# A change to a kernel

A Trainium2 kernel in raw Bass. Each change is traced through the code before it is run; then its result is given, and at the end why.

## The inputs

From the reference program:

~~~python
D_MODEL = 1024
BATCH = 1
SEQ = 256
DEPTH = 1
PLE_DIM = 256
D_POOL = 512
POOL_WINDOWS = (2, 4, 8, 16)
N_POOL_GROUPS = len(POOL_WINDOWS)
POOL_GROUP = D_POOL // N_POOL_GROUPS
D_ATTN = D_MODEL - D_POOL
N_HEADS = 8
HEAD_DIM = D_ATTN // N_HEADS
MOBA_BLOCK = 256
MOBA_TOPK = 3
Q_CHUNK = 32
NUM_BUCKETS = 32
MAX_DISTANCE = 128
D_FF = 2816
CONV_WIDTH = 3
EPS = 1e-6
D_IN = D_POOL + 3 * D_ATTN
DEPTH_2 = 2
N_MEM = 256
N_MIXERS = 3
HEAD_DIM_2 = 64
MIX_HEADS = 12
MIX_WIDTH = MIX_HEADS * HEAD_DIM_2
XA_HEADS = 4
XA_WIDTH = XA_HEADS * HEAD_DIM_2
OUT_IN = MIX_WIDTH + XA_WIDTH
ROPE_THETA = 500000.0
ROT_DIM = HEAD_DIM_2 // 4
LN_EPS = 1e-5
RMS_EPS = 1e-6
DEEPNORM_ALPHA = (2.0 * DEPTH_2) ** 0.25
DEEPNORM_BETA = (8.0 * DEPTH_2) ** -0.25
NSA_KV_HEADS = 4
NSA_GROUP = MIX_HEADS // NSA_KV_HEADS
NSA_KV_WIDTH = NSA_KV_HEADS * HEAD_DIM_2
CMP_LEN = 32
CMP_STRIDE = 16
CMP_HIDDEN = 128
SEL_BLOCK = 64
SEL_TOPK = 16
WINDOW = 512
NSA_QBLOCK = 32
MLA_Q_RANK = 256
def setup_inputs(seed=0):
    out = dict(first_inputs(seed))
    for name, value in second_inputs(seed + 1).items():
        if name != "x":
            out[name + "_2"] = value
    return out
def setup_inputs(seed=0):
    import zlib
    import numpy as np
    out = dict(_drawn_inputs(seed))
    spreads = {}
    factors = {'conv_b': 3.584,
     'nsa_cmp_pe_2': 6.227,
     'mla_q_norm_2': 8.0,
     'mla_kv_norm_2': 8.0,
     'moe_b_grp_2': 6.314,
     'moe_b_exp_2': 8.0}
    for name, (base, spread) in spreads.items():
        noise = np.random.default_rng([zlib.crc32(name.encode()), seed]).standard_normal(out[name].shape)
        drawn = base * np.exp(spread * noise) if base else spread * noise
        out[name] = __import__('jax').numpy.asarray(drawn.astype(out[name].dtype))
    for name, factor in factors.items():
        out[name] = (out[name] * factor).astype(out[name].dtype)
    return out
~~~

## The kernel

This version passes the check below. Parts that the changes do not touch are left out, as marked.

~~~python
from contextlib import ExitStack
import numpy as np
import concourse.bass as bass
from concourse import mybir
F32 = mybir.dt.float32
F32R = mybir.dt.float32r
I32 = mybir.dt.int32
ALU = mybir.AluOpType
ACT = mybir.ActivationFunctionType
AX = mybir.AxisListType
T, D = 256, 1024
KC = 8
# ... lines 13 to 17 left out
LOGITS_AT = (0, 108)
# ... lines 19 to 22 left out
def two_pi_parts():
    parts, rest = [], 2.0 * np.pi
    for _ in range(4):
# ... lines 26 to 30 left out
def constants():
# ... lines 32 to 46 left out
    for g, w in enumerate((2, 4, 8, 16)):
# ... lines 48 to 60 left out
         1024.0 * ident - (p < np.arange(128)[None, :]).astype(np.float32), np.ones((128, 128), np.float32),
         np.broadcast_to(-np.arange(CAP, dtype=np.float32), (128, CAP)),
         p - np.broadcast_to(CAP * (np.arange(32) // 4 % 4), (128, 32))], axis=1), np.float32), onehot
C_ID, C_MASK, C_COK, C_INV, C_CNT, C_RANK, C_UP, C_ONE, C_IOTA, C_TOK = 0, 128, 384, 414, 438, 502, 506, 634, 762, 794
C_ALL = C_TOK + 32
BLOCKS = [("g", 0), ("u", 0)]
for _p in range(1, 8):
    BLOCKS += [("g", _p), ("d", _p - 1), ("u", _p)]
BLOCKS.append(("d", 7))
NEAR = 4
# ... lines 71 to 76 stand in the diff
        self.psum, self.full_sem, self.evac_sem = psum, full, evac
        self.fills, self.drains, self.at, self.turn, self.size = [0] * 8, [0] * 8, {}, 0, {}
        self.turn_side = 0
    def plan(self, stage, n, banks, own=True):
        self.size[stage] = n
        for i in range(n):
            b = banks[i % len(banks)]
            self.at[stage, i] = (b, self.fills[b], self.drains[b])
            self.fills[b] += own
            self.drains[b] += 1
    def work(self, stage, n, own=True):
# ... lines 88 to 92 left out
    def ap(self, stage, i):
        return self.psum[self.at[stage, i][0]]
    def free(self, stage, i):
        b, _, d = self.at[stage, i]
        return self.evac_sem[b], d
    def full(self, stage, i):
        b, f, _ = self.at[stage, i]
        return self.full_sem[b], f + 1
    def sem_full(self, stage, i):
        return self.full_sem[self.at[stage, i][0]]
    def sem_empty(self, stage, i):
        return self.evac_sem[self.at[stage, i][0]]
    def empty(self, stage, i):
        b, _, d = self.at[stage, i]
        return self.evac_sem[b], d + 1
    def all_empty(self, stage):
        last = {}
        for i in range(self.size[stage]):
            last[self.at[stage, i][0]] = self.empty(stage, i)
        return list(last.values())
class Own:
    def __init__(self, sem):
        self.sem, self.n = sem, 0
    def step(self, ins):
        self.n += 1
        ins.then_inc(self.sem, 1)
# ... lines 119 to 124 left out
def build(nc, ins, out, const, onehot, scratch):
    ctx = ExitStack()
    with ctx:
        def sb(name, shape, dt=F32):
            return ctx.enter_context(nc.sbuf_tensor(name, shape, dt))
        def sem(name):
            return ctx.enter_context(nc.semaphore(name))
        s_cst, s_mem, s_early, s_small, s_bias, s_p, s_out = (
            sem(f"s_{n}") for n in ("cst", "mem", "early", "small", "bias", "p", "out"))
        s_xin = [sem(f"s_xin{t}") for t in range(2)]
        s_w = [sem(f"s_w{i}") for i in range(3)]
        s_wh = [sem(f"s_wh{i}") for i in range(NHALF)]
        s_g = [sem(f"s_g{i}") for i in range(2)]
        s_cast, s_cut, s_pc = sem("s_cast"), sem("s_cut"), sem("s_pc")
        s_hi = sem("s_hi")
        s_act, s_dve = sem("s_act"), sem("s_dve")
        s_sq, s_ssq = sem("s_sq"), sem("s_ssq")
        s_var, s_rstd = sem("s_var"), sem("s_rstd")
        s_z = sem("s_z")
        s_x = [sem(f"s_x{t}") for t in range(2)]
        s_id = sem("s_id")
        s_gain = sem("s_gain")
        s_first = sem("s_first")
        s_relx, s_angle, s_trig = (
            sem(f"s_{n}") for n in ("relx", "angle", "trig"))
        s_mix = sem("s_mix")
        s_s, s_mx, s_ex, s_nm, s_pv = (sem(f"s_{n}") for n in ("s", "mx", "ex", "nm", "pv"))
        s_cv1, s_cv2, s_gl, s_h2h, s_h2 = (sem(f"s_{n}") for n in ("cv1", "cv2", "gl", "h2h", "h2"))
        s_rc = sem("s_rc")
        s_kcz, s_rope, s_sgt, s_kcr, s_cse, s_csx, s_pcn = (
            sem(f"s_{n}") for n in ("kcz", "rope", "sgt", "kcr", "cse", "csx", "pcn"))
        s_msq, s_mnorm, s_mrope, s_qr, s_kp = (sem(f"s_{n}") for n in ("msq", "mnorm", "mrope", "qr", "kp"))
        s_xh = sem("s_xh")
        s_ln, s_gp, s_r = sem("s_ln"), sem("s_gp"), sem("s_r")
        s_sel, s_gx, s_gw, s_gate, s_most, s_pos, s_join = (
            sem(f"s_{n}") for n in ("sel", "gx", "gw", "gate", "most", "pos", "join"))
        MOE = ("wf", "ga", "tf", "wb", "sc", "xa", "sl", "y0", "ht", "rs", "xb", "hm", "y1", "bb", "pl", "rh",
               "uf", "ua", "uv", "gp", "mo", "dn",
               "rl", "gv")
        s_m = [{n: sem(f"s_{n}{i}") for n in MOE} for i in range(2)]
        psum = [ctx.enter_context(nc.psum_tensor(f"ps{i}", [128, 512], F32)) for i in range(8)]
        B = Banks(psum, [sem(f"s_full{i}") for i in range(8)], [sem(f"s_evac{i}") for i in range(8)])
# ... lines 167 to 175 left out
        with ExitStack() as same:
            hTr, yTr = (same.enter_context(nc.sbuf_tensor(n, [128, KC, T], F32R)) for n in ("hTr", "yTr"))
# ... lines 178 to 197 left out
        with ExitStack() as same:
            hots = same.enter_context(nc.sbuf_tensor("hots", [128, 2, T], F32R))
# ... lines 200 to 238 left out
        sgm, pl = (ar(2 * D).rearrange("p (t d) -> p t d", t=2) for _ in range(2))
# ... lines 240 to 243 left out
        pc3 = [ar(180).rearrange("p (h n) -> p h n", h=12) for _ in range(2)]
# ... lines 245 to 261 left out
        y_parts = [yTr[:, 4 * i:4 * i + 4, :].rearrange("p c t -> p (c t)") for i in range(2)]
# ... lines 263 to 269 left out
        halves = [[spare[:, :], low_half[0]] + slot_half[0] + [low_half[1]] + late_half + once_half + slot_half[1] + last_half,
                  [spare[:, :]] + slot_half[0] + slot_half[1] + low_half + late_half + once_half + last_half]
        xT = ring[:, 3072:5120].rearrange("p (c t) -> p c t", c=KC)
        turned, middle = ring[:, 0:512], ring[:, 512:1024]
# ... lines 274 to 286 left out
        trq = [ar(64).rearrange("p (h d) -> p h d", h=4) for _ in range(4)]
# ... lines 288 to 300 left out
        mrs = [sm(12).rearrange("p (k n) -> p k n", k=3) for _ in range(4)]
# ... lines 302 to 308 left out
        gs, m1, m2, off = (sm(2) for _ in range(4))
# ... lines 310 to 327 left out
        slot_gate = sm(8)
# ... lines 329 to 347 left out
        units, piece, name_of = [], [], {}
        def unit(name, parts, m=0, n=0):
# ... lines 350 to 352 left out
            units.append(dict(parts=parts, parts_so_far=before + len(parts), pieces=(len(piece), len(piece) + n)))
            for j in range(n):
                piece.append((u, j, m))
# ... lines 356 to 411 left out
        def half_number(kind, p, ee, ab):
            return 4 * BLOCKS.index((kind, p)) + 2 * ab + ee
        def expert(p, ee):
            return 4 * (2 * (p % 2) + ee) + p // 2
        def half_source(i, n):
            (kind, p), ab, ee = BLOCKS[n // 4], n // 2 % 2, n % 2
            w = ins[{"g": "moe_w_gate_2", "u": "moe_w_up_2", "d": "moe_w_down_2"}[kind]][i, expert(p, ee)]
            if kind == "d" and p == 7:
                return w[:, ab * 512:(ab + 1) * 512].rearrange("(c p) n -> p c n", p=128)
            if kind == "d":
                return w[ab * 256:(ab + 1) * 256, :].rearrange("(p c) n -> p (c n)", c=2)
            return w[ab * 512:(ab + 1) * 512, :].rearrange("(j p c) n -> p j (c n)", p=128, c=NEAR)
# ... lines 424 to 428 left out
        def logit_block(i, k):
            at = (i * KC + k) * 20 - LOGITS_AT[i]
            return wge[:, :, :, :].rearrange("p i k n -> p (i k n)")[:, at:at + 128]
        def hidden_rows(p, f):
            if p == 7:
                return slice(f * 128, f * 128 + 128)
            return slice(f // 2 * 256 + f % 2, f // 2 * 256 + 256, 2)
# ... lines 436 to 441 left out
        def half_view(i, kind, p, ee, ab, many=False):
            n = half_number(kind, p, ee, ab)
            a = halves[i][[b for m, b, _ in many_loads[i] if m == n][-1] if many else home(i, n)]
            return a.rearrange("p (c n) -> p c n", n=1024 if kind == "d" and p < 7 else 512)
        def down_view(i, p, ee, f, hf, many=False):
            if p == 7:
                return half_view(i, "d", p, ee, hf, many)[:, f, :]
            return half_view(i, "d", p, ee, f // 2, many)[:, f % 2, hf * 512:hf * 512 + 512]
        def home(i, n):
            if n < NHALF:
                return FIRST[i][n]
            often = [h for h in FIRST[i] if h not in ONCE[i]]
            return often[(n - NHALF) % len(often)]
        def guests(i, h):
            return [n for n in range(96) if home(i, n) == h]
        def half_before(i, n):
            return max(m for m in guests(i, home(i, n)) if m < n)
        def many_order(i):
            at_h = {n: FIRST[i][n] for n in range(NHALF)}
            loads = [(n, h, -1) for n, h in at_h.items()]
            late = at_h.pop(NHALF - 1)
            at_h[MOVED] = late
            loads.append((MOVED, late, NHALF - 1))
            busy = sorted(n for n, h in at_h.items() if h not in ONCE[i])
            for n in range(NHALF - 1, 96):
                old = busy.pop(0)
                at_h[n] = at_h[old]
                loads.append((n, at_h[n], old))
# ... lines 470 to 484 stand in the diff
            return max(half_done(guests(0, h)[-1]) for h in places)
        def block_done(kind, p):
            return 2 * BLOCKS.index((kind, p)) + 2
        B.plan("g0", 1, [5])
        B.work("h1", 4)
        B.work("u", 2, own=False)
        for stage in ("rows", "rb", "pe"):
            B.side(stage, 1)
        for stage in ("q", "k", "v"):
# ... lines 494 to 587 left out
        for jobs in attn:
            for j in jobs:
                j.update(J=count, q0=tiles[-1], todo=[(q, s) for q, sp in enumerate(j["S"]) for s in range(sp[2] // 128)])
# ... lines 591 to 600 left out
        def sync_program(e):
# ... lines 602 to 622 left out
            at = 8
            for name, view in (("g_ffn_pre", 8), ("pool_scale", 4), ("mla_q_norm_2", 2),
# ... lines 625 to 630 left out
                e.dma_start(rows[at:at + view, :], src).then_inc(s_early, 16)
                at += view
# ... lines 633 to 647 left out
            for i in range(2):
                for j in range(2):
                    k, half = slice(4 * j, 4 * j + 4), slice(512 * j, 512 * j + 512)
# ... lines 651 to 660 left out
            for name in names[names.index("mv0"):names.index("up2") + 1]:
# ... lines 662 to 665 left out
            for i in range(2):
                for w, name in enumerate(("ln_g_2", "ln_b_2")):
                    e.dma_start(lncols[:, i, w, :].rearrange("p (j c) -> p j c", c=NEAR),
                                ins[name][i, 0].rearrange("(j p c) -> p j c", p=128, c=NEAR)).then_inc(s_ln, 16)
            for name in names[names.index("up3"):names.index("oa1") + 1]:
                load(name)
            def expert_half(i, n, h=None):
                h = home(i, n) if h is None else h
                src = half_source(i, n)
                dst = halves[i][h]
# ... lines 676 to 681 stand in the diff
                    if less:
                        e.sem_inc(s_wh[h], 16 * less)
            def expert_loads(i, held, after):
                s = s_m[i]
                for n in range(NHALF):
                    if i == 0 and n == 1:
                        e.wait_ge(*B.full("qt", 2))
                    elif i == 0 and n == 2:
                        e.wait_ge(*consumed(held[0]))
                    elif i == 0 and n == 4:
# ... lines 692 to 706 left out
                        e.wait_ge(s_pc, 2 * (done - (done - 1 - (n - 14)) % 4))
                    elif n == 20:
                        e.wait_ge(*B.full(f"xr{i}1", 1))
                        for t in range(2):
                            e.wait_ge(s_x[t], 4 + 2 * i)
                    elif n == 21:
                        e.wait_ge(*B.full(f"lg{i}1", 0))
                    expert_half(i, FIRST[i].index(n))
                e.wait_ge(s_most, i + 1)
                n = e.value_load(most_i, min_val=0, max_val=T)
# ... lines 717 to 725 stand in the diff
                    e.wait_ge(s["wf"], last_use(10, 11))
# ... lines 727 to 733 stand in the diff
            expert_loads(0, ("n5", "oa0", "oa1"), ("m0", "m1", "ob0"))
            for name in ("uq", "ukv", "ob1"):
                load(name)
            expert_loads(1, ("uq", "ukv", "ob1"), ())
            e.wait_ge(s_x[0], 7)
            e.dma_start(out[0, 0:128, :], x[:, 0, :]).then_inc(s_out, 16)
            for hf in range(2):
                e.wait_ge(s_x[1], 7 + hf)
                e.dma_start(out[0, 128:256, hf * 512:hf * 512 + 512], x[:, 1, hf * 512:hf * 512 + 512]).then_inc(s_out, 16)
            e.wait_ge(s_out, 48)
            e.br("end_sp")
            for i in range(2):
                nc.switch_bb(f"many{i}_sp", before[i])
                s, after = s_m[i], (("m0", "m1", "ob0"), ())[i]
                e.wait_ge(s_wh[many_loads[i][NHALF][1]], 16 * (loads_before(i, many_loads[i][NHALF][1]) + 1))
                for n, h, old in many_loads[i][NHALF:]:
                    kind, p = BLOCKS[old // 4]
                    if n == MOVED:
                        pass
                    elif kind == "d":
# ... lines 754 to 760 stand in the diff
                    for name in after:
                        load(name, False)
                e.br(f"rest{i}_sp")
            nc.switch_bb("end_sp", before[1])
        def tensor_program(e):
            before = {}
            def claim(stage, i):
                sem_, n = B.free(stage, i)
                if n:
# ... lines 770 to 775 left out
            def keep_on(bank, n, width=256):
                for _ in range(n):
                    e.matmul(bank[:, 0:width], ident, mask if width == 256 else ident, start=True, stop=True)
# ... lines 779 to 826 left out
            def three(o, l, r, first, last, group=False):
                for i, (a, b) in enumerate(((0, 0), (0, 1), (1, 0))):
                    ins_ = e.matmul(o, l[a], r[b], start=first and i == 0, stop=last and i == 2, skip_group_check=group)
                return ins_
            def cut(p):
                e.wait_ge(s_cut, p + 1)
                return [a[:, 0:piece[p][2]] for a in pieces[p % 4]]
# ... lines 834 to 853 left out
            def feat3(stage, i0, pair, n, chunk, p0, turned=None):
                bks = [claim(stage, i0 + c) for c in range(2)]
                for j in range(4):
                    if turned and j % 2 == 0:
                        for t in range(2):
                            e.wait_ge(*B.empty(turned, j + t))
# ... lines 860 to 905 left out
            def attention(a):
# ... lines 907 to 910 left out
                for u in range(n + 4):
# ... lines 912 to 938 left out
                    if 3 <= u <= n + 2:
                        for i in (2 * u - 6, 2 * u - 5):
# ... lines 941 to 943 left out
                            for o, (q, s) in enumerate(j["todo"]):
# ... lines 945 to 954 left out
                    if u >= 4:
# ... lines 956 to 962 left out
                        mm = [[(j["v"][q][s], Tr[j["J"] % 4][:, o * 128:o * 128 + 128]) for o, (q, s) in enumerate(j["todo"])]
                              + j.get("extra", []) for j in two]
                        for o in range(len(mm[0])):
                            for j, m in zip(two, mm):
# ... lines 967 to 1139 left out
            def experts(i):
# ... lines 1141 to 1175 left out
                for b, d in enumerate(settled[f"moe{i}"]):
# ... lines 1177 to 1180 left out
                e.br_cond(n <= CAP, f"few{i}_pe", f"many{i}_pe")
# ... lines 1182 to 1187 left out
            def few_tokens(i, s):
                def gather(m, hf):
# ... lines 1190 to 1194 left out
                    for b in range(2):
                        if m and hf == 0:
                            e.wait_ge(s["y0"], 2 * (2 * m - 1) - 1 + b)
                            e.wait_ge(s["y1"], 2 * (2 * m - 1) - 1 + b)
# ... lines 1199 to 1206 left out
                def residual(part, hf):
                    for t in range(2):
                        e.matmul(psum[4 + 2 * t + hf][:, :], ident_r, res_parts[part][:, t, hf * 512:hf * 512 + 512],
                                 start=False, stop=False)
                def project(kind, p, bank):
                    if kind == "g" and p:
                        e.wait_ge(s["bb"], p)
                        e.wait_ge(s["gv"], 2 * p)
                    for ab in range(2):
                        if kind == "u" and p == 7 and ab:
                            e.wait_ge(s["rh"], 2)
                            for hf in range(2):
                                residual(0, hf)
                        e.wait_ge(s["xa"], 2 * (p // 2) + ab + 1)
                        e.wait_ge(s["xb"], 2 * (p // 2) + ab + 1)
                        for ee in range(2):
                            e.wait_ge(*half_loaded(i, half_number(kind, p, ee, ab)))
                        for c in range(4):
                            for ee in range(2):
                                k = 4 * ab + c
                                o = p % 2 * 128 + ee * 64
                                ins_ = e.matmul(bank[64 * ee:64 * ee + 64, :], xg[:, k, o:o + 64],
                                                half_view(i, kind, p, ee, ab)[:, c, :], start=(k == 0), stop=(k == 7))
                        ins_.then_inc(s["wf"])
                def slots_of(p):
                    e.wait_ge(s["sl"], p + 1)
                    e.wait_ge(s["gp"], 1)
                    for t in range(2):
                        g = 2 * (p % 2)
                        ins_ = e.matmul(psum[0][:, 160 * t:160 * t + 160],
                                        one_hots[:, t, g:g + 2, :, :].rearrange("p g t r -> p (g t r)"),
                                        turn_gate[:, 32 * t:32 * t + 160], start=True, stop=True)
                    ins_.then_inc(s["wb"])
                def down(p):
# ... lines 1241 to 1277 stand in the diff
                keep_on(psum[1], 2)
                for p in range(8):
                    if p:
                        e.wait_ge(s["sl"], p)
                    project("g", p, psum[0])
                    if p:
                        down(p - 1)
                        slots_of(p)
                        e.wait_ge(s["ht"], p)
# ... lines 1287 to 1289 left out
                    if p in (1, 3, 5):
                        for hf in range(2):
                            scatter(p - 1, (hf,))
                            gather(p // 2 + 1, hf)
                    elif p:
                        scatter(p - 1)
                    e.wait_ge(s["hm"], p + 1)
                    for f in range(4):
                        ins_ = e.transpose(psum[1][:, f * 128:f * 128 + 128], middle[:, hidden_rows(p, f)], ident)
                    ins_.then_inc(s["tf"])
# ... lines 1300 to 1306 stand in the diff
                    for q in range(4):
                        ins_ = e.transpose(psum[4 + b][:, q * 128:q * 128 + 128],
                                           x[:, b % 2, b // 2 * 512 + q:b // 2 * 512 + 512:NEAR], ident)
                    ins_.then_inc(s["xa"])
                e.wait_ge(s["xb"], 4)
                e.wait_ge(s_gate, i + 1)
                for t in range(2):
                    ins_ = e.transpose(psum[0][0:16, t * 128:t * 128 + 128], gate[:, t, :], ident)
                ins_.then_inc(s["gp"])
                def down(ex):
                    for hf in range(2):
                        e.wait_ge(*half_loaded(i, half_number("d", ex // 2, ex % 2, hf), True))
                    hd = yes[ex % 2]
                    e.wait_ge(s["pl"], 4 * ex + 4)
                    for f in range(4):
                        for o in range(4):
                            t, hf = o // 2, o % 2
                            ins_ = e.matmul(psum[4 + o][:, :], hd[:, f * 256 + t * 128:f * 256 + t * 128 + 128],
                                            down_view(i, ex // 2, ex % 2, f, hf, True), start=(ex == 0 and f == 0),
                                            stop=(ex == 15 and f == 3))
                    ins_.then_inc(s["dn"])
                for ex in range(16):
                    p, ee = ex // 2, ex % 2
                    for kind in "gu":
                        for ab in range(2):
                            e.wait_ge(*half_loaded(i, half_number(kind, p, ee, ab), True))
                    if ex:
                        e.wait_ge(s["y0"], ex)
                    else:
                        e.wait_ge(s["mo"], 1)
                    o = expert(p, ee)
                    e.matmul(psum[0][:, 0:256], ident[0:16, o:o + 1].broadcast_to([16, 128]), gT[0:16, :],
                             start=True, stop=True).then_inc(s["gp"])
                    for f in range(4):
                        n = 4 * ex + f
# ... lines 1342 to 1344 left out
                        for gv in range(2):
                            for c in range(KC):
                                wv = half_view(i, "gu"[gv], p, ee, c // 4, True)
# ... lines 1348 to 1350 left out
                    if ex:
                        down(ex - 1)
# ... lines 1353 to 1423 left out
            for i in range(2):
                nc.switch_bb(f"many{i}_pe", before[i])
# ... lines 1426 to 1431 left out
        def vector_program(e):
# ... lines 1433 to 1442 left out
            def low(stage, i, dst, src, high, scale=None):
                e.wait_ge(s_hi, hi.next())
# ... lines 1445 to 1449 left out
            def cut(p0, p1):
                for p in range(p0, p1):
                    u, j, m = piece[p]
# ... lines 1453 to 1459 left out
            def turned_low(stage, i0, t, dst):
                for c in range(2):
                    at = (slice(None), slice(4 * c, 4 * c + 4), slice(t * 128, t * 128 + 128))
                    low(stage, i0 + c, dst[1][at], B.ap(stage, i0 + c)[:, :].rearrange("p (c t) -> p c t", c=4), dst[0][at])
# ... lines 1464 to 1479 left out
            def add_stats(stage, i, t, hf, full):
                half = slice(hf * 512, hf * 512 + 512)
# ... lines 1482 to 1497 left out
            def rooted_norm(t, gain_loads, rooted):
                e.wait_ge(s_g[1], 16 * gain_loads)
                e.wait_ge(s_rstd, rooted)
                for part in (slice(0, 512), slice(512, 1024)) if t and gain_loads == 4 else (slice(0, 1024),):
                    e.scalar_tensor_tensor(x[:, t, part], z[:, t, part], rstd[:, t:t + 1], gains[1][:, part], ALU.mult,
                                           ALU.add).then_inc(s_x[t])
            def rope(x1, x2, k, lo, hi_, heads, tmp, p=128):
                n = hi_ - lo
                c, s = trig[0:p, 0, k, lo:hi_], trig[0:p, 1, k, lo:hi_]
                for _ in heads:
# ... lines 1508 to 1517 left out
            def attention(a, out_dst):
                jobs = attn[a]
                n = len(jobs) // 2
                for u in range(n + 5):
                    if u < n:
                        ms = unit_stats(jobs[2 * u]["J"] // 2)
                        for i in (2 * u, 2 * u + 1):
# ... lines 1525 to 1530 left out
                            for q, (lq, kk, w, mk) in enumerate(j["S"]):
                                c, m = slice(q * 256, q * 256 + w), j["half"] * nq + q
# ... lines 1533 to 1576 left out
            def gained_low(c, t):
                e.wait_ge(s_hi, hi.next())
                for q in range(4):
                    kc, at = 4 * c + q, slice(t * 128, t * 128 + 128)
                    ins_ = e.scalar_tensor_tensor(yTr[:, kc, at], B.ap("h1", 2 * c + t)[:, q * 128:q * 128 + 128],
                                                  first_gain[:, kc:kc + 1], hTr[:, kc, at].bitcast(F32), ALU.mult,
# ... lines 1583 to 1618 left out
            for n, (stage, dst) in enumerate((("u", uT), ("q", qT), ("k", kT))):
# ... lines 1620 to 1702 left out
            def gated(t, hf):
                half = slice(hf * 512, hf * 512 + 512)
# ... lines 1705 to 1826 left out
            def experts(i):
# ... lines 1828 to 1867 left out
                e.br_cond(n <= CAP, f"few{i}_dve", f"many{i}_dve")
# ... lines 1869 to 1876 left out
            def places(m):
                for t in range(2):
                    if m == 3:
                        e.memset(one_hots[:, t, 2:4, 1 - t, :].bitcast(F32), 0.0)
                    for g0, g1 in ((0, 4),) if m < 3 else ((0, 2), (2, 4)):
                        blocks = slice(0, 2) if g0 == 0 else slice(t, t + 1)
                        n = blocks.stop - blocks.start
                        shape = [128, g1 - g0, n, CAP]
                        ins_ = e.tensor_tensor(one_hots[:, t, g0:g1, blocks, :],
# ... lines 1886 to 1906 left out
            def residual(i):
                e.wait_ge(s_r, 32 * (i + 1))
                for w in range(2):
                    own.step(e.stream_shuffle(z[:, w, :], z[:, w, :], [0] * 32))
                settle()
                for t in range(2):
                    own.step(e.tensor_tensor(x[:, t, :], x[:, t, :], z[:, 0, :], ALU.mult))
                settle()
                for t in range(2):
                    own.step(e.tensor_tensor(x[:, t, :], x[:, t, :], z[:, 1, :], ALU.add))
                settle()
            def spread_gains(i):
                e.wait_ge(s_g[0], 16 * (2 + i))
                e.wait_ge(s_g[1], 16 * (3 + i))
                for w in range(2):
                    own.step(e.stream_shuffle(gains[w][:, :], gains[w][:, :], [0] * 32))
                settle()
            def finish_summed(i, s):
                stage = f"mo{i}"
                def stats(t, hf):
                    own.step(e.bn_stats(st[:, t, hf, :], B.ap(stage, 2 * t + hf)[:, :]))
# ... lines 1928 to 1934 stand in the diff
                    stats(t, 1)
                    rooted = variance(t)
                    settle()
                    e.wait_ge(s_g[0], 16 * (2 + i))
                    for hf in range(2):
                        half = slice(hf * 512, hf * 512 + 512)
                        e.scalar_tensor_tensor(z[:, t, half], B.ap(stage, 2 * t + hf)[:, :], mvv[:, t, 0:1], gains[0][:, half],
                                               ALU.subtract, ALU.mult).then_inc(B.sem_empty(stage, 2 * t + hf))
                    for hf in range(2):
# ... lines 1944 to 1953 left out
            def few_tokens(i, s):
                def keep_slots(p):
                    e.wait_ge(s["wb"], p + 1)
                    if p >= 2:
                        e.wait_ge(s["sc"], 2 * (p - 2) + 2)
                    e.tensor_copy(hots[:, p % 2, :], psum[0][:, 32:288]).then_inc(s["bb"])
                    for ee in range(2):
                        for t in range(2):
                            rows_ = slice(64 * ee + CAP * t, 64 * ee + CAP * t + CAP)
                            parts = psum[0][rows_, 288 * t:288 * t + 32].rearrange("p (m r) -> p m r", m=2)[:, :, expert(p, ee)]
                            ins_ = e.tensor_reduce(slot_gate[rows_, p:p + 1], parts, AX.X, ALU.add)
                        ins_.then_inc(s["gv"])
                def keep(m, hf):
                    e.wait_ge(s["ga"], 4 * m + 2 * hf + 2)
                    if m:
                        e.wait_ge(s["wf"], block_done("u", 2 * m - 1))
                    for c in range(2):
                        k = 4 * hf + 2 + c
                        ins_ = e.tensor_scalar(slots_by_tile(k), tile_by_slots(m, hf, 1, c), lncols[:, i, 0, k:k + 1],
                                               lncols[:, i, 1, k:k + 1], ALU.mult, ALU.add)
# ... lines 1974 to 1982 stand in the diff
                                    own_, other = (slice(64 * ee + CAP * b, 64 * ee + CAP * b + CAP) for b in (t, 1 - t))
                                    ins_ = e.scalar_tensor_tensor(y_parts[t][other, part], psum[2 + hf][own_, :],
                                                                  slot_gate[own_, p:p + 1],
                                                                  y_parts[t][own_, part].bitcast(F32), ALU.mult,
# ... lines 1987 to 1993 stand in the diff
                keep(0, 1)
                e.tensor_copy(turn_gate[:, 32:160], ident)
                gates(i)
                e.wait_ge(s_gate, i + 1)
                for t in range(2):
                    own.step(e.tensor_copy(turn_gate[:, 160 * t:160 * t + 16], gate[:, t, :]))
                settle()
                for t in range(2):
                    high, low_ = (turn_gate[:, 160 * t + a:160 * t + a + 16] for a in (0, 16))
                    ins_ = e.tensor_tensor(low_, gate[:, t, :], high.bitcast(F32), ALU.subtract)
                ins_.then_inc(s["gp"])
                for p in range(8):
# ... lines 2006 to 2017 left out
                    e.wait_ge(s["wf"], block_done("u", p))
# ... lines 2019 to 2024 left out
                    if p == 6:
                        residual(i)
# ... lines 2027 to 2029 left out
            def many_tokens(i, s):
# ... lines 2031 to 2044 left out
                residual(i)
# ... lines 2046 to 2055 left out
            for n, w in enumerate((256, 128)):
# ... lines 2057 to 2059 left out
            for t in range(2):
                for n, (c0, w) in enumerate(((0, 256), (256, 128))):
# ... lines 2062 to 2105 left out
            for i in range(2):
                nc.switch_bb(f"many{i}_dve", before[i])
# ... lines 2108 to 2118 left out
        def scalar_program(e):
# ... lines 2120 to 2123 left out
            def evac(stage, i, dst, src, scale=None, full=None):
# ... lines 2125 to 2127 left out
                else:
                    e.mul(dst, src, scale).then_inc(B.sem_empty(stage, i))
            def high(stage, i, dst, src, scale=None, full=None):
                e.wait_ge(*(full or B.full(stage, i)))
                if scale is None:
                    e.copy(dst, src).then_inc(s_hi)
                else:
                    e.mul(dst, src, scale).then_inc(s_hi)
            def turned_high(stage, i0, t, dst):
                for c in range(2):
                    at = (slice(None), slice(4 * c, 4 * c + 4), slice(t * 128, t * 128 + 128))
                    high(stage, i0 + c, dst[at], B.ap(stage, i0 + c)[:, :].rearrange("p (c t) -> p c t", c=4))
            def cast(p0, p1):
                for p in range(p0, p1):
                    u, j, m = piece[p]
# ... lines 2143 to 2158 left out
            def attention(a, out_dst):
                jobs = attn[a]
                n = len(jobs) // 2
                for u in range(n + 5):
# ... lines 2163 to 2173 left out
                    if u < n:
                        ms = unit_stats(jobs[2 * u]["J"] // 2)
                        for i in (2 * u, 2 * u + 1):
# ... lines 2177 to 2181 left out
                            for q, (lq, kk, w, mk) in enumerate(j["S"]):
                                c, m = slice(q * 256, q * 256 + w), j["half"] * nq + q
# ... lines 2184 to 2203 left out
            def gained_high(c, t):
                e.wait_ge(*B.full("h1", 2 * c + t))
                for q in range(4):
                    kc = 4 * c + q
                    ins_ = e.mul(hTr[:, kc, t * 128:t * 128 + 128], B.ap("h1", 2 * c + t)[:, q * 128:q * 128 + 128],
                                 first_gain[:, kc:kc + 1])
                ins_.then_inc(s_hi)
# ... lines 2211 to 2215 left out
            for n, (stage, dst) in enumerate((("u", uT), ("q", qT), ("k", kT))):
# ... lines 2217 to 2247 left out
            for u in range(NJ // 2):
                p0 = first_piece(f"up{u}")
                cast(p0 + 4, p0 + 8)
                for c, j in enumerate((2 * u, 2 * u + 1)):
# ... lines 2252 to 2345 left out
            def experts(i):
# ... lines 2347 to 2351 left out
                for j in range(2):
                    for t in range(2):
# ... lines 2354 to 2357 left out
                        e.mul(half, half, rstd[:, t:t + 1]).then_inc(s_xh)
# ... lines 2359 to 2361 left out
                e.br_cond(n <= CAP, f"few{i}_act", f"many{i}_act")
# ... lines 2363 to 2368 left out
            def few_tokens(i, s):
                def keep(m, hf):
                    e.wait_ge(s["ga"], 4 * m + 2 * hf + 1)
                    if m:
                        e.wait_ge(s["wf"], block_done("u", 2 * m - 1))
                    for c in range(2):
                        k = 4 * hf + c
                        ins_ = e.activation(slots_by_tile(k), tile_by_slots(m, hf, 0, c), ACT.Identity,
                                            bias=lncols[:, i, 1, k:k + 1], scale=lncols[:, i, 0, k:k + 1])
# ... lines 2378 to 2389 stand in the diff
                exponentials(i)
                for p in range(8):
                    e.wait_ge(s["wf"], block_done("g", p))
                    if p:
                        e.wait_ge(s["tf"], p)
                    e.activation(middle, psum[0][:, :], ACT.Silu).then_inc(s["sl"])
                    if p == 7:
                        e.wait_ge(s["rs"], 1)
                        for t in range(2):
                            e.mul(res_parts[0][:, t, :], x[:, t, :], ALPHA).then_inc(s["rh"])
# ... lines 2400 to 2405 left out
                    if p:
                        e.wait_ge(s["wf"], block_done("d", p - 1))
                    e.copy(turned, psum[1][:, :]).then_inc(s["ht"])
# ... lines 2409 to 2412 left out
            def many_tokens(i, s):
                exponentials(i)
                for ex in range(16):
                    e.wait_ge(s["gp"], ex + 2)
                    if ex >= 2:
                        e.wait_ge(s["pl"], 4 * ex - 4)
                    e.copy(gbcs[ex % 2], psum[0][:, 0:256]).then_inc(s["y0"])
                    for f in range(4):
                        n = 4 * ex + f
# ... lines 2422 to 2436 left out
            for t in range(2):
                for n, (c0, w) in enumerate(((0, 256), (256, 128))):
# ... lines 2439 to 2476 left out
            for i in range(2):
                nc.switch_bb(f"many{i}_act", before[i])
# ... lines 2479 to 2484 left out
        def pool_program(e):
# ... lines 2486 to 2545 left out
            def norm_gains(i):
# ... lines 2547 to 2549 left out
                for w, name in enumerate(("ln_g_2", "ln_b_2")):
                    e.dma_start(z[0:128:32, w, :], ins[name][i, 0].partition_broadcast(4)).then_inc(s_r, 16)
                for w, name in enumerate(("ln_g_2", "ln_b_2")):
# ... lines 2553 to 2575 left out
            def experts(i):
# ... lines 2577 to 2581 left out
                e.br_cond(n <= CAP, f"few{i}_pool", f"many{i}_pool")
                nc.switch_bb(f"few{i}_pool", before[i])
                e.wait_ge(s["wf"], max(half_done(FIRST[i].index(h)) for h in ONCE[i]))
# ... lines 2585 to 2608 left out
            for i in range(2):
                nc.switch_bb(f"many{i}_pool", before[i])
                s = s_m[i]
                root.n = at_branch[i]
                e.wait_ge(*half_loaded(i, MOVED))
                for n64 in range(64):
                    ex, f = n64 // 4, n64 % 4
                    e.wait_ge(s["uv"], n64 + 1)
                    e.wait_ge(s["y0"], ex + 1)
                    if ex >= 2:
                        e.wait_ge(s["dn"], ex - 1)
                    e.drain()
                    e.tensor_tensor(yes[ex % 2][:, f * 256:f * 256 + 256], tms[n64 % 3], gbcs[ex % 2],
# ... lines 2622 to 2632 left out
        def _(e):
            sync_program(e)
        @block.tensor
        def _(e):
            tensor_program(e)
        @block.vector
        def _(e):
            vector_program(e)
        @block.scalar
        def _(e):
            scalar_program(e)
        @block.gpsimd
        def _(e):
# ... lines 2646 to 2670 left out
~~~

## The check

Each version is built for the chip and then run in the instruction-level simulator with its race detector on. The run must end, and the outputs must be finite and agree with the reference within bounds. A version can fail by a data race, a semaphore race, a deadlock, NaN or inf, wrong values, a read of memory that it has not written, or a refusal by the build. The simulator fills memory that was never written with NaN and refuses most reads of bytes that still belong to an earlier tile.

## Change 1, to the kernel above

~~~diff
--- before.py
+++ after.py
@@ -71,6 +71,7 @@
 NHALF = 22
 ONCE = ((9, 19, 20), (11, 19, 20))
 MOVED = 7
+TWICE = 94
 FIRST = ([0, 1, 2, 3, 4, 5, 6, 19, *range(7, 19), 20, 21], [0, 5, 6, 1, 2, 3, 4, 19, *range(7, 19), 20, 21])
 class Banks:
     def __init__(self, psum, full, evac):
@@ -470,15 +471,17 @@
                 busy.append(n)
             return loads
         many_loads = [many_order(i) for i in range(2)]
-        loads_of = [[(len(guests(i, h)), sum(1 for m in many_loads[i] if m[1] == h)) for h in range(NHALF)] for i in range(2)]
+        loads_of = [[(sum(1 + (n >= TWICE) for n in guests(i, h)), sum(1 + (n >= TWICE) for n, b, _ in many_loads[i] if b == h))
+                     for h in range(NHALF)] for i in range(2)]
         def loads_before(i, h):
             return sum(max(loads_of[k][h]) for k in range(i))
-        def half_loaded(i, n, many=False):
+        def half_loaded(i, n, many=False, piece=1):
             h, own = home(i, n), guests(i, home(i, n))
             if many:
                 h = [b for m, b, _ in many_loads[i] if m == n][-1]
                 own = [m for m, b, _ in many_loads[i] if b == h]
-            return s_wh[h], 16 * (loads_before(i, h) + own.index(n) + 1)
+            return s_wh[h], 16 * (loads_before(i, h) + own.index(n) + 1 + (n >= TWICE and piece))
+        LAST = [(0, slice(0, 512)), (1, slice(0, 256)), (1, slice(256, 512))]
         def half_done(n):
             return 2 * (n // 4) + n % 4 // 2 + 1
         def last_use(*places):
@@ -676,6 +679,12 @@
                 if len(src.shape) == 3:
                     dst = dst.rearrange("p (j n) -> p j n", j=src.shape[1])
                 e.dma_start(dst, src).then_inc(s_wh[h], 16)
+            def last_halves(i, homes):
+                for piece in range(2):
+                    at = slice(256 * piece, 256 * piece + 256)
+                    for n, h in zip(range(TWICE, 96), homes):
+                        e.dma_start(halves[i][h].rearrange("p (c n) -> p c n", n=512)[:, :, at],
+                                    half_source(i, n)[:, :, at]).then_inc(s_wh[h], 16)
             def same_count(i, path):
                 for h in range(NHALF):
                     less = max(loads_of[i][h]) - loads_of[i][h][path]
@@ -717,9 +726,11 @@
                 before[i] = nc.cur_bb
                 e.br_cond(n <= CAP, f"few{i}_sp", f"many{i}_sp")
                 nc.switch_bb(f"few{i}_sp", before[i])
-                for n in range(NHALF, 96):
+                for n in range(NHALF, TWICE):
                     e.wait_ge(s["wf"], half_done(half_before(i, n)))
                     expert_half(i, n)
+                e.wait_ge(s["wf"], max(half_done(half_before(i, n)) for n in range(TWICE, 96)))
+                last_halves(i, [home(i, n) for n in range(TWICE, 96)])
                 if after:
                     e.wait_ge(s["wf"], last_use(2, 3))
                     load(after[0], False)
@@ -727,7 +738,7 @@
                     load(after[1], False)
                     e.wait_ge(s["wf"], last_use(12, 13))
                     load(after[2], False)
-                    e.wait_ge(s["wf"], half_done(95))
+                    e.wait_ge(s["wf"], 49)
                     same_count(i, 0)
                 e.br(f"rest{i}_sp")
                 nc.switch_bb(f"rest{i}_sp", before[i])
@@ -754,7 +765,9 @@
                         e.wait_ge(s["dn"], 2 * p + 2)
                     else:
                         e.wait_ge(s["uf"], 8 * p + 8)
-                    expert_half(i, n, h)
+                    if n < TWICE:
+                        expert_half(i, n, h)
+                last_halves(i, [many_loads[i][n - 96][1] for n in range(TWICE, 96)])
                 if after:
                     e.wait_ge(s["dn"], 16)
                     same_count(i, 1)
@@ -1241,37 +1254,39 @@
                     e.wait_ge(s["ht"], p + 1)
                     e.wait_ge(s["xa"], 2 * min(4, (p + 1) // 2 + 1))
                     e.wait_ge(s["xb"], 2 * min(4, (p + 1) // 2 + 1))
-                    for part in range(2):
+                    for part in range(2 if p < 7 else 3):
                         for ee in range(2):
-                            e.wait_ge(*half_loaded(i, half_number("d", p, ee, part)))
+                            e.wait_ge(*half_loaded(i, half_number("d", p, ee, min(part, 1)), piece=part // 2))
                         if p < 7:
-                            blocks = [(f, hf) for f in (2 * part, 2 * part + 1) for hf in range(2)]
+                            blocks = [(f, hf, slice(0, 512)) for f in (2 * part, 2 * part + 1) for hf in range(2)]
                         else:
-                            blocks = [(f, part) for f in range(4)]
-                        for f, hf in blocks:
+                            blocks = [(f, *LAST[part]) for f in range(4)]
+                        for f, hf, at in blocks:
                             for ee in range(2):
                                 o = f * 128 + ee * 64
-                                ins_ = e.matmul(psum[2 + hf][64 * ee:64 * ee + 64, :], turned[:, o:o + 64],
-                                                down_view(i, p, ee, f, hf), start=(f == 0), stop=(f == 3))
+                                ins_ = e.matmul(psum[2 + hf][64 * ee:64 * ee + 64, at], turned[:, o:o + 64],
+                                                down_view(i, p, ee, f, hf)[:, at], start=(f == 0), stop=(f == 3))
                         ins_.then_inc(s["wf"])
                 def scatter(p, halves_=(0, 1)):
                     e.wait_ge(s["bb"], p + 1)
                     for hf in halves_:
-                        if p == 7 and hf:
-                            residual(1, 1)
                         e.wait_ge(s["y0"], 2 * p + hf + 1)
                         e.wait_ge(s["y1"], 2 * p + hf + 1)
-                        if p < 7:
-                            for t in range(2):
-                                ins_ = e.matmul(psum[4 + 2 * t + hf][:, :], hots[:, p % 2, t * 128:t * 128 + 128],
-                                                y_parts[t][:, hf * 512:hf * 512 + 512], start=(p == 0), stop=False)
-                            ins_.then_inc(s["sc"])
-                            continue
+                        for t in range(2):
+                            ins_ = e.matmul(psum[4 + 2 * t + hf][:, :], hots[:, p % 2, t * 128:t * 128 + 128],
+                                            y_parts[t][:, hf * 512:hf * 512 + 512], start=(p == 0), stop=False)
+                        ins_.then_inc(s["sc"])
+                def last_scatter():
+                    e.wait_ge(s["bb"], 8)
+                    for n, (hf, at) in enumerate(LAST):
+                        if n == 1:
+                            residual(1, 1)
+                        e.wait_ge(s["y0"], 15 + n)
+                        e.wait_ge(s["y1"], 15 + n)
                         for t in range(2):
                             for part in range(2):
-                                ins_ = e.matmul(psum[4 + 2 * t + hf][:, :], hots[:, p % 2, t * 128:t * 128 + 128],
-                                                y_parts[part][:, hf * 512:hf * 512 + 512], start=False,
-                                                stop=(part == 1))
+                                ins_ = e.matmul(psum[4 + 2 * t + hf][:, at], hots[:, 1, t * 128:t * 128 + 128],
+                                                y_parts[part][:, hf * 512:hf * 512 + 512][:, at], start=False, stop=(part == 1))
                         ins_.then_inc(s["sc"])
                 gather(0, 0)
                 gather(0, 1)
@@ -1300,7 +1315,7 @@
                 e.wait_ge(s["rl"], 2)
                 residual(1, 0)
                 down(7)
-                scatter(7)
+                last_scatter()
             def many_tokens(i, s):
                 e.wait_ge(s_xh, 4 * i + 4)
                 for b in range(4):
@@ -1928,7 +1943,7 @@
                 e.wait_ge(s["sc"], 15)
                 for t in range(2):
                     stats(t, 0)
-                e.wait_ge(s["sc"], 16)
+                e.wait_ge(s["sc"], 17)
                 for t in range(2):
                     if i == 0 and t:
                         cut(first_piece("m0"), first_piece("m0") + 1)
@@ -1974,9 +1989,9 @@
                     ins_.then_inc(s["xb"])
                 def keep_down(p):
                     e.wait_ge(s["gv"], 2 * p + 2)
-                    for hf in range(2):
-                        part = slice(hf * 512, hf * 512 + 512)
-                        e.wait_ge(s["y0"], 2 * p + hf + 1)
+                    for n, (hf, at) in enumerate(LAST if p == 7 else [(0, slice(0, 512)), (1, slice(0, 512))]):
+                        part = slice(hf * 512 + at.start, hf * 512 + at.stop)
+                        e.wait_ge(s["y0"], 2 * p + n + 1)
                         if p < 7:
                             for ee in range(2):
                                 for t in range(2):
@@ -1987,7 +2002,7 @@
                                                                   ALU.subtract)
                             ins_.then_inc(s["y1"])
                             continue
-                        e.scalar_tensor_tensor(y_parts[1][:, part], psum[2 + hf][:, :], slot_gate[:, p:p + 1],
+                        e.scalar_tensor_tensor(y_parts[1][:, part], psum[2 + hf][:, at], slot_gate[:, p:p + 1],
                                                y_parts[0][:, part].bitcast(F32), ALU.mult,
                                                ALU.subtract).then_inc(s["y1"])
                 keep(0, 0)
@@ -2378,12 +2393,13 @@
                     ins_.then_inc(s["xa"])
                 def keep_down(p):
                     e.wait_ge(s["gv"], 2 * p + 2)
-                    for hf in range(2):
-                        e.wait_ge(s["wf"], block_done("d", p) - (p == 7 and hf == 0))
+                    for n, (hf, at) in enumerate(LAST if p == 7 else [(0, slice(0, 512)), (1, slice(0, 512))]):
+                        e.wait_ge(s["wf"], 47 + n if p == 7 else block_done("d", p))
                         if p:
                             e.wait_ge(s["sc"], 2 * (p - 1) + hf + 1)
                         for part in range(2 if p < 7 else 1):
-                            ins_ = e.mul(y_parts[part][:, hf * 512:hf * 512 + 512], psum[2 + hf][:, :], slot_gate[:, p:p + 1])
+                            ins_ = e.mul(y_parts[part][:, hf * 512 + at.start:hf * 512 + at.stop], psum[2 + hf][:, at],
+                                         slot_gate[:, p:p + 1])
                         ins_.then_inc(s["y0"])
                 keep(0, 0)
                 keep(0, 1)
~~~

### Trace

1. Hunks in order.
 - `TWICE = 94`: new constant.
 - `loads_of`, `half_loaded(..., piece=1)`, `LAST`: counts of `s_wh[h]`, now two per half for n >= 94.
 - `last_halves`: four DMAs in place of two, on `s_wh[h]`.
 - Few path of sync: loop ends at 94, joint `wf` wait, end wait 49.
 - Many path of sync: halves 94 and 95 go through `last_halves`.
 - Tensor `down(p)`: three parts at p = 7, column slices of `psum[3]`, `wf` gains one.
 - `scatter` / `last_scatter`: three steps, `sc` gains one.
 - Vector `finish_summed`: `sc` 17. `keep_down` on vector and scalar: three steps at p = 7, with `y0`, `y1` and `wf` 47..49.

2. Are 94 and 95 the right halves? `BLOCKS` has 2 + 21 + 1 = 24 entries and `("d", 7)` has index 23. `half_number("d", 7, ee, ab)` = 92 + 2·ab + ee, so 94 and 95 are ab = 1, ee = 0 and 1. `half_source` gives `w[:, 512:1024]` as [128, c, 512], and `[:, :, at]` takes 256 columns. The destination `halves[i][h].rearrange("p (c n) -> p c n", n=512)` has the same layout as `half_view` with n = 512 for p = 7. Shapes and bytes agree.

3. Are the homes free when reloaded? For i = 0, `often` drops 9, 19 and 20 and holds 19 places. Half 94 has index 72 % 19 = 15, place 16; half 95 has index 16, place 17. For i = 1 `often` also gives 16 and 17. The earlier guests are 75 and 76, with `half_done` 38 and 39; the maximum, 39, is waited for. That closes.

4. Could `load(after[...])` overwrite places still read by the third part? The printed waits use places 2, 3, 10, 11, 12 and 13. Their last guests are 81, 82, 88, 89, 90 and 91, not 94 or 95. The final wait is now `wf` 49, the count after the third part. That closes.

5. `wf` counts. Before `down(7)`, 23 blocks of two give 46. The parts bring 47, 48 and 49. Scalar waits `47 + n`: 47, 48, 49. `y0` before p = 7 is 14, and the three steps make 15, 16, 17. `last_scatter` waits `15 + n`, vector waits `2 * 7 + n + 1`; these match. `sc` before is 14, then 15, 16, 17; scalar's `2 * 6 + hf + 1` is 13, then 14 twice. `finish_summed` waits 15, then 17. No count is short, so no deadlock shows.

6. `s_wh` counts with real values. `loads_of` counts the two halves twice on both paths, and `same_count` pads from it. For half 94 on the few path, `own.index(n)` is the last index k. `half_loaded(..., piece=0)` asks 16·(base + k + 1); with piece = 1 it asks 16·(base + k + 2). The totals are reachable.

7. What meets the piece = 0 wait? `last_halves` issues, without any wait in between: piece 0 of 94 on `s_wh[16]`, piece 0 of 95 on `s_wh[17]`, piece 1 of 94 on `s_wh[16]`, piece 1 of 95 on `s_wh[17]`. So two DMAs are in flight on `s_wh[16]`, each adding 16. In `down(7)` at part = 1, the argument is `piece=part // 2` = 0, and tensor waits for only the first 16.

8. Is the first DMA's completion fixed by queue order? The Trainium skill, on DMA, says a DMA's 16 engines finish independently, that completion is not first-in first-out per issuing engine, and that with two DMAs in flight on one semaphore a wait for the first full count can pass before the first has landed, since early increments of the second fill it. Here, for example, 12 increments of piece 0 and 4 of piece 1 satisfy the wait. Tensor would then multiply by columns 0:256 whose data is partly absent. Nothing printed separates the two DMAs.

9. Did the old code have that state on `s_wh`? On the few path each home got one DMA, and its next was issued only after `wf` showed the previous guest used, which implies its full count was seen. One load per home was in flight, so every threshold had one set of increments. The new code removes that property; the wait at part = 1 is one that different increments can meet. It lies on the few path, and both experts layers take `last_halves` there.

10. PSUM in `down(7)`. Part 1 writes `psum[3][.., 0:256]` and increments `wf` to 48. Part 2 writes `psum[3][.., 256:512]` after only `half_loaded` with piece 1. Does it clear part 1's data? `start=(f == 0)` clears written-bits of the whole bank, not data, and part 1's accumulation is over. The values survive.

11. Does anyone read bank 3 during part 2? Scalar at n = 1 waits `wf` 48 and does `e.mul(..., psum[2 + hf][:, at], ...)` with hf = 1, reading bank 3 columns 0:256. Vector then reads the same columns after `y0` 16. Tensor at part 2 waits for neither `y0` nor `y1`. So a tensor write and scalar or vector reads meet in one bank and quadrants with no order. The Trainium skill on PSUM says disjoint columns of one bank still collide. Scalar's n = 2 read and vector's n = 1 read of bank 3 are unordered too. This is a second fault, a bank conflict.

12. `last_scatter`. Both pieces of hf = 1 accumulate with `start=False` into `psum[5]` and `psum[7]` behind `residual(1, 1)`, which adds the residual once. Vector reads these banks only after `sc` 17. `hots[:, 1, ...]` equals `p % 2` for p = 7. `y_parts` column ranges are distinct. This closes.

13. Operands of the three-step reads are fp32 PSUM slices with per-partition scalars, and one PSUM tensor input for vector; both are legal.

14. Weighing. Two faults stand: the part-1 wait on `s_wh[16]` and `s_wh[17]`, which two unordered DMAs can satisfy, and the bank 3 overlap. The wait is reached first, in `down(7)` before `wf` 48 exists, so before scalar's early read. It is ambiguous on every schedule. The forecast is a semaphore race reported first, with the bank conflict as the main alternative.

Verdict before the run: it fails with a semaphore race (chance of passing: 18 in 100).

### Result

The version failed with a semaphore race.

~~~text
SemaphoreRace: PE (I-5264) waits for semaphore $128 s_wh16 >= 80, which can be met by SP (I-386) (incremented it to 80) and also by SP (I-388) (incremented it to 96): on hardware the wait may pass after either.
~~~

## Trying a fix

Steps 6 to 8 found this: `>= 80` is half 94's piece-0 wait; I-386 and I-388 are its pieces on `s_wh16`. Each semaphore must carry one piece of both halves, all counted. Many-path `down` then needs both. Step 11's bank overlap needs another bank: `psum[1]`, free after `ht`.

~~~diff
--- before.py
+++ after.py
@@ -477,10 +477,13 @@
             return sum(max(loads_of[k][h]) for k in range(i))
         def half_loaded(i, n, many=False, piece=1):
+            n = TWICE + piece if n >= TWICE else n
             h, own = home(i, n), guests(i, home(i, n))
             if many:
                 h = [b for m, b, _ in many_loads[i] if m == n][-1]
                 own = [m for m, b, _ in many_loads[i] if b == h]
-            return s_wh[h], 16 * (loads_before(i, h) + own.index(n) + 1 + (n >= TWICE and piece))
+            return s_wh[h], 16 * (loads_before(i, h) + own.index(n) + 1 + (n >= TWICE))
         LAST = [(0, slice(0, 512)), (1, slice(0, 256)), (1, slice(256, 512))]
+        def down_bank(hf, at):
+            return psum[1 if at.start == 256 else 2 + hf]
         def half_done(n):
             return 2 * (n // 4) + n % 4 // 2 + 1
@@ -685,5 +688,5 @@
                     for n, h in zip(range(TWICE, 96), homes):
                         e.dma_start(halves[i][h].rearrange("p (c n) -> p c n", n=512)[:, :, at],
-                                    half_source(i, n)[:, :, at]).then_inc(s_wh[h], 16)
+                                    half_source(i, n)[:, :, at]).then_inc(s_wh[homes[piece]], 16)
             def same_count(i, path):
                 for h in range(NHALF):
@@ -1265,5 +1268,5 @@
                             for ee in range(2):
                                 o = f * 128 + ee * 64
-                                ins_ = e.matmul(psum[2 + hf][64 * ee:64 * ee + 64, at], turned[:, o:o + 64],
+                                ins_ = e.matmul(down_bank(hf, at)[64 * ee:64 * ee + 64, at], turned[:, o:o + 64],
                                                 down_view(i, p, ee, f, hf)[:, at], start=(f == 0), stop=(f == 3))
                         ins_.then_inc(s["wf"])
@@ -1331,5 +1334,6 @@
                 def down(ex):
                     for hf in range(2):
-                        e.wait_ge(*half_loaded(i, half_number("d", ex // 2, ex % 2, hf), True))
+                        for part in range(1 + (ex > 13)):
+                            e.wait_ge(*half_loaded(i, half_number("d", ex // 2, ex % 2, hf), True, part))
                     hd = yes[ex % 2]
                     e.wait_ge(s["pl"], 4 * ex + 4)
@@ -2003,5 +2007,5 @@
                             ins_.then_inc(s["y1"])
                             continue
-                        e.scalar_tensor_tensor(y_parts[1][:, part], psum[2 + hf][:, at], slot_gate[:, p:p + 1],
+                        e.scalar_tensor_tensor(y_parts[1][:, part], down_bank(hf, at)[:, at], slot_gate[:, p:p + 1],
                                                y_parts[0][:, part].bitcast(F32), ALU.mult,
                                                ALU.subtract).then_inc(s["y1"])
@@ -2399,5 +2403,5 @@
                             e.wait_ge(s["sc"], 2 * (p - 1) + hf + 1)
                         for part in range(2 if p < 7 else 1):
-                            ins_ = e.mul(y_parts[part][:, hf * 512 + at.start:hf * 512 + at.stop], psum[2 + hf][:, at],
+                            ins_ = e.mul(y_parts[part][:, hf * 512 + at.start:hf * 512 + at.stop], down_bank(hf, at)[:, at],
                                          slot_gate[:, p:p + 1])
                         ins_.then_inc(s["y0"])
~~~

In layer 0, `s_wh16` gets both first pieces and `s_wh17` both second pieces. Each wait asks 96, which needs both DMAs, and `loads_of` keeps its totals. `psum[1]` is free after `ht` 8, and `last_scatter` waits for its last readers through `y0` and `y1` 17. The risks are a left-out wait that still expects 48 or 16, and a left-out use of bank 1. Neither is likely, so a pass is expected. Chance of passing: 80 in 100.

The patched version stopped with an error in the simulator.

~~~text
RuntimeError: I-5300: start=False matmul into ps5 outside an open accumulation group in that PSUM bank (none started, already stopped, or the data belongs to another group): missing start=True?
~~~

### A second try, on top of the first

The run shows the first fault gone: the simulator got past the wait that raced, and stopped at another fault, which that race had hidden. The message names a `start=False` matmul into `ps5`, which is `psum[4 + 2 * t + hf]` with t = 0 and hf = 1. That bank's group opens in `scatter(0, ...)` with `start=(p == 0)`. In `last_scatter`, step n = 1 ends with `stop=(part == 1)` on columns 0:256, which closes the bank's group. Step n = 2 then adds to columns 256:512 of the same bank with `start=False`, outside any open group. The change brought this in by splitting hf = 1 over two steps with a stop in each. A repair is to stop `ps5` and `ps7` only at n = 2; a new start would lose the sums.

~~~diff
--- before.py
+++ after.py
@@ -1290,5 +1290,6 @@
                             for part in range(2):
                                 ins_ = e.matmul(psum[4 + 2 * t + hf][:, at], hots[:, 1, t * 128:t * 128 + 128],
-                                                y_parts[part][:, hf * 512:hf * 512 + 512][:, at], start=False, stop=(part == 1))
+                                                y_parts[part][:, hf * 512:hf * 512 + 512][:, at], start=False,
+                                                stop=(part == 1 and n != 1))
                         ins_.then_inc(s["sc"])
                 gather(0, 0)
~~~

Banks 4 and 6 still stop at n = 0, and banks 5 and 7 now stop once, at n = 2, after all their additions. Vector reads banks 5 and 7 only after `sc` 17, so nothing reads an open group. The message speaks of the bank, so the last stop on columns 256:512 should close it whole. What remains is a left-out wait with an old count, which would show only later in the run. Chance of passing: 84 in 100.

The patched version passed the check.

The race is gone after the first try. The second only moves a `stop` flag that the simulator's group rule needed. The bank hunk was not tested alone, and nothing shows that the many-path hunk ran; nothing was run on a chip. It is a cure, and the change's pieces stay. On the many path, expert 14 now waits for half 95 too. "Each semaphore must carry one piece of both halves" is too strong: a separate semaphore for the second pieces would also do. Step 11's overlap did not strictly need another bank either: a tensor wait for `y0` 16 and `y1` 16 before part 2 would also order those accesses.

## Why change 1 failed

An increment that a wait did not count but that could fill its count is safe only when it is ordered after the wait or after the increments that it counted. Piece 1 was ordered after neither. Before the change, on the few path, the next load of a home waited for the use of the previous guest, and so for the wait itself. On a chip the matmul could read columns 0:256 before they land, so the harm is real (not run).

The second fault is one of the accumulation group. The simulator lets a `start=False` matmul without `skip_group_check` add only inside a group that is open in its bank, and here the stop on columns 0:256 closed the group for the bank's other columns on the same partitions too. So among such matmuls only the last addition of the group may carry it. Other partitions are kept apart: in `down`, the matmul with ee = 0 and f = 3 stops before the one with ee = 1 adds to the same bank with `start=False`, and the runs got past that. The Trainium skill on PSUM gives the last-matmul flag no observable effect on hardware, so on a chip this stop alone would not change the sums (not run).

The trace in hindsight. The forecast was right, and for the right cause. Steps 7 and 8 decided it: two DMAs on `s_wh[16]` and a wait for only the first 16. Step 6 left the values as symbols.

Step 12 closed wrongly. It looked at `start`, at the residual and at the columns, but not at `stop`: in `last_scatter`, step n = 1 set it while columns 256:512 of the same banks were still to be accumulated. The first try's forecast missed this as well, and its run stopped there.

Step 11's overlap in bank 3 was never reported. The first run ended with the semaphore race, and both tries already used `psum[1]`, so whether the checker would have reported the overlap is not shown. By the rule that step 11 names, the accesses can collide on a chip when they meet in time (not run). The patched version lacks it.

To carry over. When one DMA is split into pieces so that a consumer can start after the first, check that no two pieces in flight share the semaphore whose intermediate value is waited for. Check too that a split PSUM result is not written in the bank and quadrants where an earlier piece is still being read, and that an accumulation split by columns, without `skip_group_check`, carries its stop only on the last addition of its group to that bank and those partitions.
